# Limiting the relative-bias construction in gen_bias to the keys a query block can see

A Trainium2 kernel in Tile, reviewed for correctness before it was run.

## The reference

~~~python
import math
import jax, jax.numpy as jnp
from jax import lax
import numpy as np
D_MODEL = 2048
BATCH = 1
SEQ = 256
DEPTH = 1
BRANCH_WIDTH = 1024
N_BRANCH = 3
A_HEADS = 8
A_KV_HEADS = 2
A_HEAD_DIM = 128
A_WIDTH = A_HEADS * A_HEAD_DIM
IDX_HEADS = 16
IDX_DIM = 64
TOPK_MAX = 256
IDX_SCALE = (IDX_DIM ** -0.5) * (IDX_HEADS ** -0.5)
A_SCALE = A_HEAD_DIM ** -0.5
B_HEADS = 8
B_Q_RANK = 512
B_KV_RANK = 256
B_NOPE = 128
B_ROPE = 64
B_QK_DIM = B_NOPE + B_ROPE
B_V = 128
B_WIDTH = B_HEADS * B_V
B_SCALE = B_QK_DIM ** -0.5
ROPE_THETA = 10000.0
N_MEM = 256
C_HEADS = 4
C_HEAD_DIM = 256
C_WIDTH = C_HEADS * C_HEAD_DIM
C_SCALE = C_HEAD_DIM ** -0.5
REL_BUCKETS = 32
REL_MAX_DIST = 128
Q_BLOCK = 128
EPS = 1e-6
IN_SIZES = (
    A_WIDTH,
    A_KV_HEADS * A_HEAD_DIM,
    A_KV_HEADS * A_HEAD_DIM,
    A_WIDTH,
    IDX_HEADS * IDX_DIM,
    IDX_DIM,
    IDX_HEADS,
    B_Q_RANK,
    B_KV_RANK,
    B_ROPE,
    B_WIDTH,
    C_WIDTH,
    C_WIDTH,
    N_BRANCH * D_MODEL,
)
IN_WIDTH = int(sum(IN_SIZES))
IN_OFFSETS = [int(o) for o in np.cumsum(IN_SIZES)[:-1]]
def rms_norm(x, g):
    x32 = x.astype(jnp.float32)
    y = x32 * lax.rsqrt(jnp.mean(x32 * x32, axis=-1, keepdims=True) + EPS)
    return (y * g.astype(jnp.float32)).astype(x.dtype)
def apply_rope(x, cos, sin):
    x32 = x.astype(jnp.float32)
    half = x.shape[-1] // 2
    x1, x2 = x32[..., :half], x32[..., half:]
    return jnp.concatenate([x1 * cos - x2 * sin, x2 * cos + x1 * sin], axis=-1).astype(x.dtype)
def t5_bucket(dist):
    n = jnp.maximum(dist, 0)
    max_exact = REL_BUCKETS // 2
    nf = jnp.maximum(n, 1).astype(jnp.float32)
    large = max_exact + (jnp.log(nf / max_exact) / math.log(REL_MAX_DIST / max_exact)
                         * (REL_BUCKETS - max_exact)).astype(jnp.int32)
    large = jnp.minimum(large, REL_BUCKETS - 1)
    return jnp.where(n < max_exact, n, large)
_gather_rows = jax.vmap(lambda a, i: a[i])
def dsa_attention(q, k, v, q_idx, k_idx, w_idx, pos, rel_table):
    bsz, seq = q.shape[0], q.shape[1]
    topk = min(TOPK_MAX, seq // 4)
    n_blocks = seq // Q_BLOCK
    rep = A_HEADS // A_KV_HEADS
    key_ids = jnp.arange(seq)
    k_idx32 = k_idx.astype(jnp.float32)
    def block(i):
        start = i * Q_BLOCK
        qi = lax.dynamic_slice_in_dim(q_idx, start, Q_BLOCK, axis=1).astype(jnp.float32)
        wi = lax.dynamic_slice_in_dim(w_idx, start, Q_BLOCK, axis=1).astype(jnp.float32)
        qb = lax.dynamic_slice_in_dim(q, start, Q_BLOCK, axis=1)
        pq = lax.dynamic_slice_in_dim(pos, start, Q_BLOCK, axis=1)
        t_ids = start + jnp.arange(Q_BLOCK)
        causal = key_ids[None, :] <= t_ids[:, None]
        dots = jnp.einsum('bthd,bsd->bths', qi, k_idx32)
        score = jnp.einsum('bths,bth->bts', jax.nn.relu(dots), wi) * IDX_SCALE
        score = jnp.where(causal[None], score, -jnp.inf)
        _, sel = lax.top_k(score, topk)
        kg = _gather_rows(k, sel)
        vg = _gather_rows(v, sel)
        pk = _gather_rows(pos, sel)
        qg = qb.reshape(bsz, Q_BLOCK, A_KV_HEADS, rep, A_HEAD_DIM)
        logits = jnp.einsum('btgrd,btkgd->btgrk', qg, kg).astype(jnp.float32) * A_SCALE
        bias = rel_table[t5_bucket(pq[:, :, None] - pk)].astype(jnp.float32)
        bias = bias.reshape(bsz, Q_BLOCK, topk, A_KV_HEADS, rep).transpose(0, 1, 3, 4, 2)
        valid = sel <= t_ids[None, :, None]
        logits = jnp.where(valid[:, :, None, None, :], logits + bias, -jnp.inf)
        p = jax.nn.softmax(logits, axis=-1).astype(v.dtype)
        o = jnp.einsum('btgrk,btkgd->btgrd', p, vg)
        return o.reshape(bsz, Q_BLOCK, A_HEADS, A_HEAD_DIM)
    out = lax.map(block, jnp.arange(n_blocks))
    return jnp.moveaxis(out, 0, 1).reshape(bsz, seq, A_HEADS, A_HEAD_DIM)
def mla_attention(q, k, v):
    bsz, seq = q.shape[0], q.shape[1]
    n_blocks = seq // Q_BLOCK
    key_ids = jnp.arange(seq)
    def block(i):
        start = i * Q_BLOCK
        qb = lax.dynamic_slice_in_dim(q, start, Q_BLOCK, axis=1)
        logits = jnp.einsum('bthd,bshd->bhts', qb, k).astype(jnp.float32) * B_SCALE
        causal = key_ids[None, :] <= (start + jnp.arange(Q_BLOCK))[:, None]
        logits = jnp.where(causal, logits, -jnp.inf)
        p = jax.nn.softmax(logits, axis=-1).astype(v.dtype)
        return jnp.einsum('bhts,bshd->bthd', p, v)
    out = lax.map(block, jnp.arange(n_blocks))
    return jnp.moveaxis(out, 0, 1).reshape(bsz, seq, q.shape[2], v.shape[-1])
def memory_attention(q, k, v):
    logits = jnp.einsum('bshd,bmhd->bhsm', q, k).astype(jnp.float32) * C_SCALE
    p = jax.nn.softmax(logits, axis=-1).astype(v.dtype)
    return jnp.einsum('bhsm,bmhd->bshd', p, v)
def first_inputs(seed: int = 0) -> dict:
    key = jax.random.key(seed)
    ks = jax.random.split(key, 24)
    f32 = jnp.float32
    def nrm(k, shape, fan_in):
        return jax.random.normal(k, shape, f32) * (fan_in ** -0.5)
    def gain(k, shape):
        return 1.0 + 0.02 * jax.random.normal(k, shape, f32)
    x = jax.random.normal(ks[0], (BATCH, SEQ, D_MODEL), f32)
    mem = jax.random.normal(ks[1], (BATCH, N_MEM, D_MODEL), f32)
    positions = jnp.broadcast_to(jnp.arange(SEQ, dtype=jnp.int32)[None, :], (BATCH, SEQ))
    rel_bias = 0.5 * jax.random.normal(ks[2], (REL_BUCKETS, A_HEADS), f32)
    return {
        "x": x,
        "mem": mem,
        "positions": positions,
        "rel_bias": rel_bias,
        "norm_g": gain(ks[3], (DEPTH, D_MODEL)),
        "mem_norm_g": gain(ks[4], (DEPTH, D_MODEL)),
        "w_in": nrm(ks[5], (DEPTH, D_MODEL, IN_WIDTH), D_MODEL),
        "a_q_norm_g": gain(ks[6], (DEPTH, A_HEAD_DIM)),
        "a_k_norm_g": gain(ks[7], (DEPTH, A_HEAD_DIM)),
        "b_q_lat_norm_g": gain(ks[8], (DEPTH, B_Q_RANK)),
        "b_kv_lat_norm_g": gain(ks[9], (DEPTH, B_KV_RANK)),
        "w_b_uq": nrm(ks[10], (DEPTH, B_Q_RANK, B_HEADS * B_QK_DIM), B_Q_RANK),
        "w_b_ukv": nrm(ks[11], (DEPTH, B_KV_RANK, B_HEADS * (B_NOPE + B_V)), B_KV_RANK),
        "b_q_norm_g": gain(ks[12], (DEPTH, B_QK_DIM)),
        "b_k_norm_g": gain(ks[13], (DEPTH, B_QK_DIM)),
        "w_mem_kv": nrm(ks[14], (DEPTH, D_MODEL, 2 * C_WIDTH), D_MODEL),
        "c_q_norm_g": gain(ks[15], (DEPTH, C_HEAD_DIM)),
        "c_k_norm_g": gain(ks[16], (DEPTH, C_HEAD_DIM)),
        "w_branch": nrm(ks[17], (DEPTH, N_BRANCH, BRANCH_WIDTH, D_MODEL), BRANCH_WIDTH),
        "w_out": nrm(ks[18], (DEPTH, D_MODEL, D_MODEL), D_MODEL),
    }
def first_block(x, mem, positions, rel_bias, norm_g, mem_norm_g, w_in, a_q_norm_g, a_k_norm_g,
              b_q_lat_norm_g, b_kv_lat_norm_g, w_b_uq, w_b_ukv, b_q_norm_g, b_k_norm_g,
              w_mem_kv, c_q_norm_g, c_k_norm_g, w_branch, w_out):
    bsz, seq, d = x.shape
    n_mem = mem.shape[1]
    inv_freq = 1.0 / (ROPE_THETA ** (jnp.arange(0, B_ROPE, 2, dtype=jnp.float32) / B_ROPE))
    ang = positions.astype(jnp.float32)[..., None] * inv_freq
    cos = jnp.cos(ang)[:, :, None, :]
    sin = jnp.sin(ang)[:, :, None, :]
    for l in range(DEPTH):
        h = rms_norm(x, norm_g[l])
        proj = h @ w_in[l]
        (aq, ak, av, az, iq, ik, iw, bcq, bckv, bkpe, bz, cq, cz, gates) = jnp.split(
            proj, IN_OFFSETS, axis=-1)
        aq = rms_norm(aq.reshape(bsz, seq, A_HEADS, A_HEAD_DIM), a_q_norm_g[l])
        ak = rms_norm(ak.reshape(bsz, seq, A_KV_HEADS, A_HEAD_DIM), a_k_norm_g[l])
        av = av.reshape(bsz, seq, A_KV_HEADS, A_HEAD_DIM)
        iq = iq.reshape(bsz, seq, IDX_HEADS, IDX_DIM)
        o_a = dsa_attention(aq, ak, av, iq, ik, iw, positions, rel_bias).reshape(bsz, seq, A_WIDTH)
        qb = (rms_norm(bcq, b_q_lat_norm_g[l]) @ w_b_uq[l]).reshape(bsz, seq, B_HEADS, B_QK_DIM)
        qb = rms_norm(qb, b_q_norm_g[l])
        qb = jnp.concatenate([qb[..., :B_NOPE], apply_rope(qb[..., B_NOPE:], cos, sin)], axis=-1)
        kv = (rms_norm(bckv, b_kv_lat_norm_g[l]) @ w_b_ukv[l]).reshape(bsz, seq, B_HEADS, B_NOPE + B_V)
        k_nope, vb = kv[..., :B_NOPE], kv[..., B_NOPE:]
        k_pe = jnp.broadcast_to(bkpe[:, :, None, :], (bsz, seq, B_HEADS, B_ROPE))
        kb = rms_norm(jnp.concatenate([k_nope, k_pe], axis=-1), b_k_norm_g[l])
        kb = jnp.concatenate([kb[..., :B_NOPE], apply_rope(kb[..., B_NOPE:], cos, sin)], axis=-1)
        o_b = mla_attention(qb, kb, vb).reshape(bsz, seq, B_WIDTH)
        mkv = rms_norm(mem, mem_norm_g[l]) @ w_mem_kv[l]
        ck = rms_norm(mkv[..., :C_WIDTH].reshape(bsz, n_mem, C_HEADS, C_HEAD_DIM), c_k_norm_g[l])
        cv = mkv[..., C_WIDTH:].reshape(bsz, n_mem, C_HEADS, C_HEAD_DIM)
        cq = rms_norm(cq.reshape(bsz, seq, C_HEADS, C_HEAD_DIM), c_q_norm_g[l])
        o_c = memory_attention(cq, ck, cv).reshape(bsz, seq, C_WIDTH)
        u = jnp.stack([o_a * jax.nn.silu(az), o_b * jax.nn.silu(bz), o_c * jax.nn.silu(cz)],
                      axis=2)
        y_br = jnp.einsum('bsnw,nwd->bsnd', u, w_branch[l])
        g = jax.nn.sigmoid(gates.reshape(bsz, seq, N_BRANCH, d))
        merged = jnp.einsum('bsnd,bsnd->bsd', g, y_br)
        x = x + merged @ w_out[l]
    return x
D_HGRN = D_MODEL // 2
HGRN_HEAD_DIM = 128
HGRN_HEADS = D_HGRN // HGRN_HEAD_DIM
D_CONV = D_MODEL - D_HGRN
D_MIX = D_HGRN + D_CONV
CONV_WIDTH = 3
CHUNK = 64
D_FF = -(-8 * D_MODEL // (3 * 256)) * 256
SPLIT_SIZES = (D_HGRN, D_HGRN, D_HGRN, D_HGRN, D_HGRN, D_CONV, D_CONV, D_CONV)
D_IN_PROJ = sum(SPLIT_SIZES)
SPLIT_OFFSETS = [int(o) for o in np.cumsum(SPLIT_SIZES)[:-1]]
def _rmsnorm(x, w):
    x32 = x.astype(jnp.float32)
    y = x32 * lax.rsqrt(jnp.mean(x32 * x32, axis=-1, keepdims=True) + EPS)
    return (y * w.astype(jnp.float32)).astype(x.dtype)
def _lower_bounds(lb_param):
    c = jnp.cumsum(jax.nn.softmax(lb_param.astype(jnp.float32), axis=0), axis=0)
    return c - c[0:1]
def _chunk_recurrence(q, k, v, log_f):
    bsz, s, h, dk = q.shape
    dv = v.shape[-1]
    n = s // CHUNK
    def to_chunks(t):
        return t.reshape(bsz, n, CHUNK, h, t.shape[-1]).transpose(1, 0, 3, 2, 4)
    mask = jnp.tril(jnp.ones((CHUNK, CHUNK), dtype=bool))[:, :, None]
    def step(state, inp):
        qi, ki, vi, gi = inp
        b = jnp.cumsum(gi, axis=-2)
        o_inter = jnp.einsum('bhck,bhkv->bhcv', qi * jnp.exp(b), state)
        diff = b[..., :, None, :] - b[..., None, :, :]
        decay = jnp.exp(jnp.where(mask, diff, -jnp.inf))
        scores = jnp.einsum('bhtk,bhsk,bhtsk->bhts', qi, ki, decay)
        o_intra = jnp.einsum('bhts,bhsv->bhtv', scores, vi)
        b_last = b[..., -1:, :]
        new_state = state * jnp.exp(b_last)[..., 0, :, None] + jnp.einsum(
            'bhck,bhcv->bhkv', ki * jnp.exp(b_last - b), vi)
        return new_state, o_inter + o_intra
    state0 = jnp.zeros((bsz, h, dk, dv), jnp.float32)
    _, o = lax.scan(step, state0, (to_chunks(q), to_chunks(k), to_chunks(v), to_chunks(log_f)))
    return o.transpose(1, 0, 3, 2, 4).reshape(bsz, s, h, dv)
def _hgrn2_mixer(q_pre, fz_fwd, fz_bwd, i_pre, gate, lb_f, lb_b, norm_w):
    bsz, s, _ = q_pre.shape
    def heads(t):
        return t.reshape(bsz, s, HGRN_HEADS, HGRN_HEAD_DIM).astype(jnp.float32)
    q = jax.nn.silu(heads(q_pre))
    v = heads(i_pre)
    def gates(fz, lb):
        lb = lb.reshape(HGRN_HEADS, HGRN_HEAD_DIM)
        log_f = jnp.logaddexp(jnp.log(lb), jnp.log1p(-lb) + jax.nn.log_sigmoid(heads(fz)))
        return -jnp.expm1(log_f), log_f
    k_f, g_f = gates(fz_fwd, lb_f)
    k_b, g_b = gates(fz_bwd, lb_b)
    o_fwd = _chunk_recurrence(q, k_f, v, g_f)
    flip = lambda t: jnp.flip(t, axis=1)
    o_bwd = flip(_chunk_recurrence(flip(q), flip(k_b), flip(v), flip(g_b)))
    o = _rmsnorm(o_fwd + o_bwd, norm_w.reshape(HGRN_HEADS, HGRN_HEAD_DIM))
    o = o.reshape(bsz, s, D_HGRN) * jax.nn.silu(gate.astype(jnp.float32))
    return o.astype(q_pre.dtype)
def _short_conv_mixer(b_gate, c_gate, h, conv_w):
    u = c_gate * h
    rhs = conv_w[:, None, :].astype(u.dtype)
    y = lax.conv_general_dilated(u, rhs, window_strides=(1,), padding=((1, 1),),
                                 dimension_numbers=('NWC', 'WIO', 'NWC'),
                                 feature_group_count=D_CONV)
    return b_gate * y
def second_inputs(seed: int = 0) -> dict:
    key = jax.random.key(seed)
    ks = jax.random.split(key, 12)
    f32 = jnp.float32
    nrm = lambda k, shape, fan_in: jax.random.normal(k, shape, f32) * (fan_in ** -0.5)
    return {
        "x": jax.random.normal(ks[0], (BATCH, SEQ, D_MODEL), f32),
        "attn_norm_w": 1.0 + 0.02 * jax.random.normal(ks[1], (DEPTH, D_MODEL), f32),
        "w_in": nrm(ks[2], (DEPTH, D_MODEL, D_IN_PROJ), D_MODEL),
        "lb_fwd": 0.1 * jax.random.normal(ks[3], (DEPTH, D_HGRN), f32),
        "lb_bwd": 0.1 * jax.random.normal(ks[4], (DEPTH, D_HGRN), f32),
        "hgrn_norm_w": 1.0 + 0.02 * jax.random.normal(ks[5], (DEPTH, D_HGRN), f32),
        "conv_w": nrm(ks[6], (DEPTH, CONV_WIDTH, D_CONV), CONV_WIDTH),
        "w_out": nrm(ks[7], (DEPTH, D_MIX, D_MODEL), D_MIX),
        "ffn_norm_w": 1.0 + 0.02 * jax.random.normal(ks[8], (DEPTH, D_MODEL), f32),
        "w_gate_up": nrm(ks[9], (DEPTH, D_MODEL, 2 * D_FF), D_MODEL),
        "w_down": nrm(ks[10], (DEPTH, D_FF, D_MODEL), D_FF),
        "final_norm_w": 1.0 + 0.02 * jax.random.normal(ks[11], (D_MODEL,), f32),
    }
def second_block(x, attn_norm_w, w_in, lb_fwd, lb_bwd, hgrn_norm_w, conv_w, w_out,
              ffn_norm_w, w_gate_up, w_down, final_norm_w):
    lbs_f = _lower_bounds(lb_fwd)
    lbs_b = _lower_bounds(lb_bwd)
    for l in range(DEPTH):
        h = _rmsnorm(x, attn_norm_w[l])
        proj = jnp.einsum('bsd,de->bse', h, w_in[l])
        q_pre, fz_f, fz_b, i_pre, gate, b_gate, c_gate, h_conv = jnp.split(proj, SPLIT_OFFSETS, axis=-1)
        y_rec = _hgrn2_mixer(q_pre, fz_f, fz_b, i_pre, gate, lbs_f[l], lbs_b[l], hgrn_norm_w[l])
        y_conv = _short_conv_mixer(b_gate, c_gate, h_conv, conv_w[l])
        mixed = jnp.concatenate([y_rec, y_conv], axis=-1)
        x = x + jnp.einsum('bse,ed->bsd', mixed, w_out[l])
        h2 = _rmsnorm(x, ffn_norm_w[l])
        g, u = jnp.split(jnp.einsum('bsd,df->bsf', h2, w_gate_up[l]), 2, axis=-1)
        x = x + jnp.einsum('bsf,fd->bsd', jax.nn.silu(g) * u, w_down[l])
    return _rmsnorm(x, final_norm_w)
def setup_inputs(seed=0):
    out = dict(first_inputs(seed))
    for name, value in second_inputs(seed + 1).items():
        if name != "x":
            out[name + "_2"] = value
    return out
def reference(
    x, mem, positions, rel_bias, norm_g, mem_norm_g, w_in, a_q_norm_g, a_k_norm_g,
    b_q_lat_norm_g, b_kv_lat_norm_g, w_b_uq, w_b_ukv, b_q_norm_g, b_k_norm_g, w_mem_kv,
    c_q_norm_g, c_k_norm_g, w_branch, w_out, attn_norm_w_2, w_in_2, lb_fwd_2, lb_bwd_2,
    hgrn_norm_w_2, conv_w_2, w_out_2, ffn_norm_w_2, w_gate_up_2, w_down_2, final_norm_w_2,
):
    x = first_block(
        x, mem, positions, rel_bias, norm_g, mem_norm_g, w_in, a_q_norm_g, a_k_norm_g,
        b_q_lat_norm_g, b_kv_lat_norm_g, w_b_uq, w_b_ukv, b_q_norm_g, b_k_norm_g, w_mem_kv,
        c_q_norm_g, c_k_norm_g, w_branch, w_out,
    )
    return second_block(
        x, attn_norm_w_2, w_in_2, lb_fwd_2, lb_bwd_2, hgrn_norm_w_2, conv_w_2, w_out_2,
        ffn_norm_w_2, w_gate_up_2, w_down_2, final_norm_w_2,
    )
_drawn_inputs = setup_inputs
def setup_inputs(seed=0):
    import zlib
    import numpy as np
    out = dict(_drawn_inputs(seed))
    spreads = {}
    factors = {'norm_g': 3.949,
     'mem_norm_g': 8.0,
     'a_q_norm_g': 8.0,
     'a_k_norm_g': 8.0,
     'b_q_lat_norm_g': 8.0,
     'b_kv_lat_norm_g': 8.0,
     'b_q_norm_g': 8.0,
     'b_k_norm_g': 8.0,
     'c_q_norm_g': 8.0,
     'c_k_norm_g': 8.0,
     'hgrn_norm_w_2': 200.0,
     'ffn_norm_w_2': 83.983,
     'final_norm_w_2': 23.709,
     'rel_bias': 2.855,
     'attn_norm_w_2': 8.0}
    for name, (base, spread) in spreads.items():
        noise = np.random.default_rng([zlib.crc32(name.encode()), seed]).standard_normal(out[name].shape)
        drawn = base * np.exp(spread * noise) if base else spread * noise
        out[name] = __import__('jax').numpy.asarray(drawn.astype(out[name].dtype))
    for name, factor in factors.items():
        out[name] = (out[name] * factor).astype(out[name].dtype)
    return out
~~~

## The kernel before

This version passed the check below.

Parts that the change does not touch are left out, as marked.

~~~python
import math
from collections import deque
from contextlib import ExitStack
import numpy as np
import concourse.bass as bass
import concourse.tile as tile
from concourse import mybir
F32 = mybir.dt.float32
F32R = mybir.dt.float32r
I32 = mybir.dt.int32
AF = mybir.ActivationFunctionType
ALU = mybir.AluOpType
AX = mybir.AxisListType
P = 128
S = 256
D = 2048
EPS = 1e-6
NEG = 1e30
SENT = float(np.finfo(np.float32).min)
A_SCALE = 128 ** -0.5
B_SCALE = 192 ** -0.5
C_SCALE = 256 ** -0.5
IDX_SCALE = (64 ** -0.5) * (16 ** -0.5)
KG = 2
RAW = 4
LA = 3
NSLOT = 43
NQ = 3
WARM = 4
T2 = 5
RAMP = 6
# ... lines 32 to 34 left out
def shape_constants():
# ... lines 36 to 48 left out
    k5[:, 0] = np.tile(thr, 4)
# ... lines 50 to 53 left out
    c["k_freq"] = np.tile(inv.astype(np.float32)[None], (P, 1))
    return c
class Slots:
    def __init__(self, pool, n):
        self.pool, self.free, self.of = pool, deque(range(n)), {}
    def get(self, shape, dtype, name):
        assert self.free, f"no slot for {name}: " + " ".join(sorted(v[2] for v in self.of.values()))
        i = self.free.popleft()
        t = self.pool.tile([P, 1024], dtype, name=name, tag=f"u{i}")
# ... lines 63 to 86 left out
class Piece:
    w, first, last, then, needs, side, begin = None, False, False, False, (), True, None
class Chunk(Piece):
    def __init__(self, job, ks):
# ... lines 91 to 99 left out
    def prod(self, b, outs=None, tiles=range(2)):
# ... lines 101 to 104 left out
        for part in range(2):
# ... lines 106 to 108 left out
            for kk, k in enumerate(self.ks):
                hi, lo = self.job.xk(k)
                for t in tiles:
                    x, y = hi[:, t * P:(t + 1) * P], lo[:, t * P:(t + 1) * P]
                    if part == 0:
                        b.nc.tensor.matmul(outs[t], x, self.wh[:, kk], start=self.first and kk == 0, stop=False)
                        b.nc.tensor.matmul(outs[t], y, self.wh[:, kk], start=False, stop=False)
                    else:
                        b.nc.tensor.matmul(outs[t], x, self.wl[:, kk], start=False, stop=self.last and kk == len(self.ks) - 1)
    def done(self, b):
        b.slots.put(self.wh, self.wl)
# ... lines 120 to 141 left out
class PairChunk(Chunk):
# ... lines 143 to 145 left out
    def prod(self, b):
# ... lines 147 to 150 left out
        for part in range(2):
            for kk, k in enumerate(self.ks):
                hi, lo = self.job.xk(k)
                for t in range(2):
                    x, y = hi[:, t * P:(t + 1) * P], lo[:, t * P:(t + 1) * P]
                    if part == 0:
                        b.nc.tensor.matmul(outs[t], x, self.wh[:, kk], start=self.first and kk == 0 and t == 1, stop=False)
                        b.nc.tensor.matmul(outs[t], y, self.wh[:, kk], start=False, stop=False)
                    else:
                        b.nc.tensor.matmul(outs[t], x, self.wl[:, kk], start=False, stop=self.last and kk == len(self.ks) - 1)
    def done(self, b):
        b.slots.put(self.wh, self.wl)
# ... lines 163 to 177 left out
class QuadPart(Piece):
# ... lines 179 to 204 left out
    def prod(self, b):
# ... lines 206 to 208 left out
        for j, n in enumerate(self.names):
# ... lines 210 to 212 left out
            end = self.last and n in ("P1", "P5", "P6", "P7")
            b.nc.tensor.matmul(P_[n], h, self.wh[:, j], start=self.first, stop=False)
            b.nc.tensor.matmul(P_[n], l, self.wh[:, j], start=False, stop=False)
            b.nc.tensor.matmul(P_[n], h, self.wl[:, j], start=False, stop=end)
    def done(self, b):
        b.slots.put(self.wh, self.wl)
        if self.last:
            P_ = self.pair.p
# ... lines 221 to 236 left out
class Builder:
    def __init__(self, nc, tc, I, out, ctx):
        self.nc, self.tc, self.I, self.out = nc, tc, I, out
        pool = lambda name, bufs, **k: ctx.enter_context(tc.tile_pool(name=name, bufs=bufs, **k))
# ... lines 241 to 258 left out
    def tt(self, out, a, b, op, eng="v"):
        self.debt[eng] += self.cols(out) * (1.04e-3 if eng == "v" else 2.3e-3) + 0.08
        (self.nc.vector if eng == "v" else self.nc.gpsimd).tensor_tensor(out, a, b, op=op)
    def ts(self, out, a, s1, s2=None, op0=ALU.mult, op1=None, eng="v"):
        self.debt[eng] += self.cols(out) * 1.04e-3 + 0.08
        k = {} if op1 is None else {"op1": op1}
        (self.nc.vector if eng == "v" else self.nc.gpsimd).tensor_scalar(out, a, s1, s2, op0=op0, **k)
    def stt(self, out, a, s, b, op0, op1):
        self.debt["v"] += self.cols(out) * 1.04e-3 + 0.08
        self.nc.vector.scalar_tensor_tensor(out, a, s, b, op0=op0, op1=op1)
    def red(self, out, in_, op=ALU.add, negate=None):
        self.debt["v"] += self.cols(in_) * 1.04e-3 + 0.08
        k = {} if negate is None else {"negate": negate}
        self.nc.vector.tensor_reduce(out, in_, axis=AX.X, op=op, **k)
    def copy(self, out, in_, eng="v"):
        if eng == "a":
            self.act(out, in_)
        else:
            self.debt["v"] += self.cols(out) * 1.04e-3 + 0.08
            self.nc.vector.tensor_copy(out, in_)
    def mm(self, out, lhsT, rhs, start=True, stop=True):
        self.debt["p"] += self.cols(rhs) * 1.67e-3
        self.nc.tensor.matmul(out, lhsT, rhs, start=start, stop=stop)
    def mm3(self, out, a, b, start=True, stop=True):
        self.mm(out, a[0], b[0], start, False)
        self.mm(out, a[1], b[0], False, False)
        self.mm(out, a[0], b[1], False, stop)
    def split(self, hi, lo, src, g=None):
        if g is None:
# ... lines 288 to 296 left out
    def bank(self, i, name):
        return self.pps.tile([P, 512], F32, name=name, tag=f"b{i}")
# ... lines 299 to 313 left out
    def lo(self, src, wh):
        wl = self.slots.get(src.shape, F32R, "wl")
        self.nc.vector.tensor_tensor(wl, src, wh.bitcast(F32), op=ALU.subtract)
        return wl
    def drop(self, raw):
        self.slots.put(raw)
        self.live -= 1
    def work(self, shape, name, dtype=F32, bufs=None):
        if bufs is None and math.prod(shape[1:]) == 512:
            t = self.pw.tile([P, 512], dtype, name=name, tag="t2", bufs=T2)
# ... lines 324 to 328 left out
        return self.pw.tile(shape, dtype, name=name, tag=name, **({} if bufs is None else {"bufs": bufs}))
    def const(self, shape, name, dtype=F32):
        return self.pc.tile(shape, dtype, name=name, tag=name)
    def rstd(self, out, ss, width):
# ... lines 333 to 336 left out
        self.nc.gpsimd.tensor_tensor(out, t, self.cneg[:, :n], op=ALU.pow)
    def add(self, gen, urgent=False):
        (self.urgent if urgent else self.lanes).append([gen, 0])
    def done(self, ev):
        self.events.add(ev)
    def wait(self, *evs):
        while not all(e in self.events for e in evs):
            yield 1
    def _advance(self, lane):
# ... lines 346 to 353 left out
        except StopIteration:
            return False
    def side(self, force=False):
        self.urgent = [l for l in self.urgent if self._advance(l)]
        for l in list(self.lanes):
# ... lines 359 to 362 left out
        for e, s in (("a", 1.5), ("v", 1.4), ("g", 2.6), ("p", 9.0)):
            self.debt[e] = max(0.0, self.debt[e] - s)
    def force(self, ev):
        n = 0
        while ev not in self.events:
            self.side(True)
            n += 1
            assert n < 3000, f"{ev} never comes"
    def load(self):
        d = self.nd
# ... lines 373 to 407 left out
    def drive(self):
# ... lines 409 to 414 left out
        for i, p in enumerate(self.all):
# ... lines 416 to 418 left out
            if type(p) is Chunk and p.job.evac is None:
                break
            for ev in p.needs:
                self.force(ev)
            p.prod(self)
            p.done(self)
            if p.side:
                self.side()
        for t in range(2):
# ... lines 428 to 432 left out
            self.finish(t)
    def gen_T(self, src, hi, lo, g=None, ev=None, free=(), nk=4, pause=False):
        def trs(b):
            p = self.ps()
# ... lines 437 to 462 left out
        if free:
            self.slots.put(*free)
        if ev:
            self.done(ev)
    def evac_scaled(self, dst, rs):
        def f(pts):
# ... lines 469 to 483 left out
    def attend(self, rounds):
        st = {}
        def s0(r):
            L = self.ps().rearrange("p (j s) -> p j s", j=2)
# ... lines 488 to 520 left out
        def s4(r):
            (ph, pl), nst, dv = r.pop("PTs"), r["ns"] // P, r["dv"]
            o = self.ps()[:, :2 * dv].rearrange("p (j d) -> p j d", j=2)
            for j in range(2):
                for b in range(nst):
                    if pl is None:
                        self.mm(o[:, j, :], ph[:, j, b, :], r["v"](j, b), b == 0, b == nst - 1)
                    else:
                        self.mm3(o[:, j, :], (ph[:, j, b, :], pl[:, j, b, :]), r["v"](j, b), b == 0, b == nst - 1)
            r["O"] = o
        def s5(r):
            o, dv = r.pop("O"), r["dv"]
            rs = self.work([P, 2], "rsum")
            self.nc.vector.reciprocal(rs, r.pop("sm"))
            self.tt(r["out"], o, rs.unsqueeze(2).to_broadcast([P, 2, dv]), ALU.mult)
        read, make = ((s5, 5), (s3, 3), (s1, 1)), ((s4, 4), (s2, 2), (s0, 0))
# ... lines 537 to 543 left out
    def constants(self):
# ... lines 545 to 549 left out
        self.cneg = self.const([P, 16], "cneg")
        nc.vector.memset(self.cneg, -0.5)
        self.vT0 = self.const([P, 16], "vT0")
    def constants2(self):
# ... lines 554 to 580 left out
        rel = self.const([P, 2, 8], "rel")
        nc.vector.memset(rel, 0.0)
        for b in range(4):
            nc.gpsimd.dma_start(rel[32 * b:32 * b + 32, 0, :], I["rel_bias"])
# ... lines 585 to 593 left out
        self.vT = self.const([P, nr], "vT")
        self.copy(self.vT, p[:, :nr])
        c = self.vcol
        self.gaq = self.const([P, 1], "gaq")
# ... lines 598 to 611 left out
        posf = self.const([P, 2], "posf")
        self.copy(posf, posc)
        ang = tmp[:, 768:832].rearrange("p (a b) -> p a b", a=2)
        for t in range(2):
# ... lines 616 to 649 left out
        hi_i, lo_i = tmi[:, 256:512], tmi[:, 512:768]
        self.nc.vector.tensor_scalar(hi_i, posb, 12, None, op0=ALU.arith_shift_right)
        self.nc.vector.tensor_scalar(lo_i, posb, 4095, None, op0=ALU.bitwise_and)
        self.posS = self.const([P, 256], "posS")
        plo = tmp[:, 256:512]
        self.copy(self.posS, hi_i)
        self.copy(plo, lo_i)
        h0, l0 = self.const([P, 1], "h0"), self.const([P, 1], "l0")
        self.copy(h0, self.posS[:, 0:1])
        self.copy(l0, plo[:, 0:1])
        self.ts(self.posS, self.posS, h0, 4096.0, ALU.subtract, ALU.mult)
        self.ts(plo, plo, l0, None, ALU.subtract)
        self.tt(self.posS, self.posS, plo, ALU.add)
        yield 1
        sel = tmp[:, 512:768].rearrange("p (g f) -> p g f", f=4)
        self.tt(sel, self.posS.rearrange("p (g f) -> p g f", f=4), self.k5[:, 1:5].unsqueeze(1).to_broadcast([P, 64, 4]), ALU.mult)
        self.ptile = self.const([P, 64], "ptile")
        self.red(self.ptile, sel)
        self.ts(self.ptile, self.ptile, self.k5[:, 0:1], None, ALU.subtract)
        dl = self.const([P, 8], "dl")
        self.tt(dl, rel[:, 0, :], rel[:, 1, :], ALU.subtract)
        db = tmp[:, 0:224]
        self.nc.vector.memset(db, 0.0)
        self.tt(db[:, 96:128].rearrange("p (a b) -> p a b", a=4), dl.unsqueeze(1).to_broadcast([P, 4, 8]),
                self.k5[:, 1:5].unsqueeze(2).to_broadcast([P, 4, 8]), ALU.mult)
        self.dbt = self.slots.get([P, 2, 224], F32R, "dbt")
        self.dbh, self.dbl = self.dbt[:, 0, :], self.dbt[:, 1, :]
        self.copy(self.dbh, db)
        self.tt(self.dbl, db, self.dbh.bitcast(F32), ALU.subtract)
        self.slots.put(tmp, tmi)
        self.done("bucket")
    def warm(self):
        z = self.work([P, 512], "warm")
        self.nc.vector.memset(z, 0.0)
        self.zero = z
        self.busy(WARM)
        y = self.work([P, 512], "warm")
        self.act(y[:, :8], z[:, :8], AF.Square)
    def busy(self, n):
        p = self.ps()
        for _ in range(n):
            self.nc.tensor.matmul(p[:, :256], self.zero[:, :P], self.zero[:, :256], start=True, stop=True)
    def gains0(self):
        p = self.ps()
        self.nc.tensor.transpose(p[:, :16], self.vr0[:16], self.ident[:16, :16])
        self.copy(self.vT0, p[:, :16])
        self.slots.put(self.vr0)
    def gen_in(self, src, name, g0, r, hs, ls, at, every):
        tiles = [self.slots.get([P, 2, 512], F32, f"{name}{c}") for c in range(4)]
        def load(c):
            if c == 0 and at < 0:
                half = lambda h: self.nc.sync.dma_start(tiles[0][:, :, h * 256:(h + 1) * 256],
                                                        src[:, h * 256:(h + 1) * 256].rearrange("(b p) n -> p b n", p=P))
                half(0)
                self.second = lambda: half(1)
                self.done(f"{name}L{c}")
                return
            self.nc.sync.dma_start(tiles[c], src[:, c * 512:(c + 1) * 512].rearrange("(b p) n -> p b n", p=P))
            self.done(f"{name}L{c}")
        if at < 0:
            load(0)
        for c in range(1 if at < 0 else 0, 4):
            self.pre.setdefault(max(at, 0) + every * c, []).append(lambda c=c: load(c))
        yield 0
        ss = self.const([P, 2, 4], f"ss_{name}")
        for c in range(4):
            t = tiles[c]
            yield from self.wait(f"{name}L{c}")
            yield from self.gen_T(lambda b, j: t[:, b, j * P:(j + 1) * P], hs[c], ls[c],
                                  g=lambda j: (self.vT0 if g0 is None else self.vT)[:, (g0 or 0) + 4 * c + j:(g0 or 0) + 4 * c + j + 1], ev=f"{name}T{c}", pause=at < 0 and c == 0)
            yield 1
            for b in range(2):
                sq = self.work([P, 768], "sq", bufs=1)[:, :512]
                self.act(sq, t[:, b, :], AF.Square, accum_out=ss[:, b, c:c + 1])
            self.slots.put(t)
        s2 = self.const([P, 2], f"s2_{name}")
        self.red(s2, ss)
        self.rstd(r, s2, D)
        self.done(f"r_{name}")
    def gen_cT(self, blk, tag, g, dst, ev):
        ss = self.work([P, 2, 2], "ss4", bufs=4)
        for t in range(2):
            self.head_ss(ss[:, t, :], blk[:, t, :].rearrange("p (h w) -> p h w", h=2), 2, 256)
            yield 1
        rs = self.work([P, 2, 2], "rs4", bufs=4)
        self.rstd(rs.rearrange("p a b -> p (a b)"), ss.rearrange("p a b -> p (a b)"), 256)
        for t in range(2):
            v = blk[:, t, :].rearrange("p (h w) -> p h w", h=2)
            self.tt(v, v, rs[:, t, :].unsqueeze(2).to_broadcast([P, 2, 256]), ALU.mult, "g")
        yield 3
        banks = []
        for b in range(2):
            p = self.ps()
            for jj in range(2):
                for t in range(2):
                    self.tr(p[:, jj * 256 + t * P:jj * 256 + (t + 1) * P], blk[:, t, (2 * b + jj) * P:(2 * b + jj + 1) * P])
            banks.append(p)
        self.slots.put(blk)
        yield 1
        for b, p in enumerate(banks):
            for d in range(2):
                self.split(dst[0][:, 2 * b + d, :], dst[1][:, 2 * b + d, :], p[:, 256 * d:256 * d + 256], g[:, d:d + 1])
        self.done(ev)
    def gen_C(self):
        sl = self.slots
        yield from self.wait("vT")
        pair = lambda n: (sl.get([P, 4, 256], F32R, n + "h"), sl.get([P, 4, 256], F32R, n + "l"))
        self.o["c"] = []
        for b in range(2):
            yield from self.wait(f"ck{b}")
            kT = pair(f"ckT{b}")
            yield from self.gen_cT(self.ck[b], f"k{b}", self.gck, kT, f"ckT{b}")
            yield from self.wait(f"cq{b}")
            qT = pair(f"cqT{b}")
            yield from self.gen_cT(self.cq[b], f"q{b}", self.gcq, qT, f"cqT{b}")
            v = pair(f"cv{b}")
            cv = self.cv[b].rearrange("p a b -> p (a b)")
            for i in range(2):
                part = lambda x: x.rearrange("p a b -> p (a b)")[:, 512 * i:512 * i + 512]
                self.split(part(v[0]), part(v[1]), cv[:, 512 * i:512 * i + 512])
                yield 1
            sl.put(self.cv[b])
            vv = [x.rearrange("p a b -> p (a b)").rearrange("p (s n) -> p s n", s=2) for x in v]
            o = sl.get([P, 2, 512], F32, f"oc{b}")
            self.o["c"].append(o)
            rounds = []
            for t in range(2):
                def logits(L, t=t):
                    for j in range(2):
                        for d in range(2):
                            self.mm3(L[:, j, :], [x[:, 2 * j + d, t * P:(t + 1) * P] for x in qT], [x[:, 2 * j + d, :] for x in kT], d == 0, d == 1)
                rounds.append(dict(logits=logits, ns=256, add=None, dv=256,
                                   v=lambda j, st: [x[:, st, j * 256:(j + 1) * 256] for x in vv],
                                   out=o[:, t, :].rearrange("p (j d) -> p j d", j=2)))
            yield from self.attend(rounds)
            sl.put(*kT, *qT, *v)
        self.done("o_c")
    def gen_bias(self):
        yield from self.wait("bucket")
        sl = self.slots
        self.bias = [sl.get([P, 8, P], F32, "bias0"), sl.get([P, 4, 256], F32, "bias1a"), sl.get([P, 4, 256], F32, "bias1b")]
        nc = self.nc
        dram = [self.pd.tile([8 * P, P * (i + 1)], F32, name=f"biasd{i}", tag=f"biasd{i}") for i in range(2)]
        def steps(u):
            tt, ng = (0, 4) if u < 2 else (1, 2)
            ns = P * (tt + 1)
            ms = [sl.get([P, 2, 512], F32R, "stepm") for _ in range(2)]
            g0 = 32 * tt + 4 * (u - 2 * tt) * ng
            thr = self.ptile[:, g0:g0 + 4 * ng].rearrange("p (i j) -> p j i", j=4)
            pos = self.posS[:, :ns].unsqueeze(1).to_broadcast([P, ng, ns])
            for j in range(4):
                self.tt(ms[j // 2][:, j % 2, :].rearrange("p (i s) -> p i s", i=ng), pos,
                        thr[:, j, :].unsqueeze(2).to_broadcast([P, ng, ns]), ALU.is_le)
            return ms
        m = steps(0)
        for u in range(6):
            tt, ng = (0, 4) if u < 2 else (1, 2)
            yield 3
            p = self.ps()
            for j in range(4):
                w = slice(96 - 32 * j, 224 - 32 * j)
                self.mm(p, self.dbh[:, w], m[j // 2][:, j % 2, :], j == 0, False)
                self.mm(p, self.dbl[:, w], m[j // 2][:, j % 2, :], False, j == 3)
            sl.put(*m)
            m = steps(u + 1) if u < 5 else None
            yield 1
            e = self.work([P, 512], "bev")
            self.copy(e, p, "a" if u % 2 else "v")
            g0 = (u - 2 * tt) * ng
            nc.gpsimd.dma_start(dram[tt][P * g0:P * (g0 + ng), :].rearrange("(g p) s -> p g s", p=P), e.rearrange("p (g s) -> p g s", g=ng))
            if u in (1, 5):
                v = dram[tt].rearrange("(t h) s -> t h s", h=8)
                if tt == 0:
                    nc.gpsimd.dma_start(self.bias[0], v)
                else:
                    for q in range(2):
                        nc.gpsimd.dma_start(self.bias[1 + q], v[:, 4 * q:4 * q + 4, :])
        sl.put(self.dbt)
        self.done("bias")
    def gen_index(self):
        sl = self.slots
        yield from self.wait("ikw")
        ikd = self.work([P, 2, 2, 64], "ikd", bufs=1)
        self.copy(ikd, self.mA[:, :, 0:64].unsqueeze(2).to_broadcast([P, 2, 2, 64]))
        iw = self.const([P, 2, 16], "iw")
        self.ts(iw, self.mA[:, :, 64:80], IDX_SCALE)
        yield 1
        p = self.ps()
        for t in range(2):
            self.tr(p[:, t * P:(t + 1) * P], ikd[:, t, :, :].rearrange("p a b -> p (a b)"))
        yield 1
        ikt = sl.get([P, 2, 256], F32R, "ikT")
        self.nc.vector.memset(ikt[64:128, 1, :].bitcast(F32), 0.0)
        self.act(ikt[:, 0, :], p[:, :256])
        self.tt(ikt[0:64, 1, :], p[0:64, :256], ikt[0:64, 0, :].bitcast(F32), ALU.subtract)
        yield from self.wait("iq1")
        iqT = []
        for b in range(2):
            banks = []
            for q in range(2):
                p = self.ps()
                for jj in range(2):
                    for t in range(2):
                        self.tr(p[:, jj * 256 + t * P:jj * 256 + (t + 1) * P], self.iq[b][:, t, (2 * q + jj) * P:(2 * q + jj + 1) * P])
                banks.append(p)
            sl.put(self.iq[b])
            yield 1
            for q, p in enumerate(banks):
                x = sl.get([P, 2, 2, 256], F32R, f"iqT{b}{q}")
                iqT.append(x)
                for e in range(2):
                    src = p[64 * e:64 * e + 64].rearrange("p (a t) -> p a t", a=2)
                    self.act(x[0:64, :, e, :], src)
                    self.tt(x[64:128, :, e, :], src, x[0:64, :, e, :].bitcast(F32), ALU.subtract)
                yield 1
        ct = self.ctile
        accs = [ct[:, 384:512], ct[:, 512:768]]
        for tt in (1, 0):
            ns, acc = P * (tt + 1), accs[tt]
            cm = self.cm3[:, :P] if tt == 0 else self.cm3[:, P:]
            nh = 512 // ns
            groups = [list(range(q, q + nh)) for q in range(0, 16, nh)]
            first = [True]
            def s0(r):
                p = self.ps().rearrange("p (j s) -> p j s", j=nh)
                for i, h in enumerate(r["h"]):
                    x = iqT[h // 4][:, (h // 2) % 2, h % 2, tt * P:(tt + 1) * P]
                    self.mm(p[:, i, :], x, ikt[:, 0, :ns], True, False)
                    self.mm(p[:, i, :], x, ikt[:, 1, :ns], False, True)
                r["p"] = p
            def s1(r):
                z = self.work([P, 512], "relu")
                self.act(z, r.pop("p").rearrange("p j s -> p (j s)"), AF.Relu)
                r["z"] = z.rearrange("p (j s) -> p j s", j=nh)
            def s2(r):
                z = r.pop("z")
                for i, h in enumerate(r["h"]):
                    self.stt(acc, z[:, i, :], iw[:, tt, h:h + 1], cm if first[0] else acc, ALU.mult, ALU.add)
                    first[0] = False
            rounds = [dict(h=g) for g in groups]
            for n in range(len(rounds) + 2):
                for i, f in ((2, s2), (1, s1), (0, s0)):
                    if 0 <= n - i < len(rounds):
                        f(rounds[n - i])
                yield 1
        sl.put(*iqT, ikt)
        self.am = {}
        for r in range(8):
            for tt in (1, 0):
                m8 = self.work([P, 8], "m8", bufs=4)
                self.nc.vector.max(m8, accs[tt])
                self.nc.vector.match_replace(accs[tt], in_to_replace=m8, in_values=accs[tt], imm_value=SENT)
                self.debt["v"] += 0.34 * (tt + 1)
            yield 1
        for tt in (1, 0):
            acc = accs[tt]
            self.am[tt] = ct[:, 0:P] if tt == 0 else ct[:, P:384]
            self.ts(self.am[tt], acc, SENT, -1.0, ALU.is_equal, ALU.add)
            self.stt(self.am[tt], self.am[tt], NEG, self.causal[:, :P] if tt == 0 else self.causal[:, P:], ALU.mult, ALU.add)
        self.done("sel")
    def gen_head128(self, blk, nh, dst, g, off=0):
        ss = self.work([P, 2, 4], "ss8", bufs=4)
        for t in range(2):
            self.head_ss(ss[:, t, :nh], blk[:, t, off:off + nh * P].rearrange("p (h w) -> p h w", h=nh), nh, P)
            yield 1
        rs = self.work([P, 2, 4], "rs8", bufs=4)
        for t in range(2):
            self.rstd(rs[:, t, :nh], ss[:, t, :nh], P)
        for t in range(2):
            v = blk[:, t, off:off + nh * P].rearrange("p (h w) -> p h w", h=nh)
            self.tt(v, v, rs[:, t, :nh].unsqueeze(2).to_broadcast([P, nh, P]), ALU.mult, "g")
        yield 4
        banks = []
        for b in range(nh // 2):
            p = self.ps()
            for jj in range(2):
                for t in range(2):
                    c = off + (2 * b + jj) * P
                    self.tr(p[:, jj * 256 + t * P:jj * 256 + (t + 1) * P], blk[:, t, c:c + P])
            banks.append(p)
        yield 1
        for b, p in enumerate(banks):
            d = dst[:, 2 * b:2 * b + 2, :].rearrange("p a b -> p (a b)")
            if b % 2:
                self.ts(d, p, g)
            else:
                self.act(d, p, AF.Copy, scale=g)
    def gen_A(self):
        sl = self.slots
        yield from self.gen_index()
        yield from self.wait("vT", "akav")
        kT = sl.get([P, 2, 256], F32, "akT")
        yield from self.gen_head128(self.akav, 2, kT, self.gak)
        qT = []
        for b in range(2):
            yield from self.wait(f"aq{b}")
            qT.append(sl.get([P, 4, 256], F32, f"aqT{b}"))
            yield from self.gen_head128(self.aq[b], 4, qT[b], self.gaq[:, 0:1])
            sl.put(self.aq[b])
        yield from self.wait("bias")
        for i, x in enumerate(self.bias):
            ns = P if i == 0 else 256
            nh = 8 if i == 0 else 4
            for h in range(0, nh, 4):
                self.tt(x[:, h:h + 4, :], x[:, h:h + 4, :], self.am[min(i, 1)].unsqueeze(1).to_broadcast([P, 4, ns]), ALU.add, "g")
                yield 1
        yield 2
        self.o["a"] = [sl.get([P, 2, 512], F32, f"oa{b}") for b in range(2)]
        rounds = []
        for b in range(2):
            for t in range(2):
                for q in range(2):
                    def logits(L, b=b, t=t, q=q):
                        ns = P * (t + 1)
                        for j in range(2):
                            h = 2 * q + j
                            self.mm(L[:, j, :ns], qT[b][:, h, t * P:(t + 1) * P], kT[:, b, :ns])
                    rounds.append(dict(logits=logits, ns=P * (t + 1), dv=P,
                                       add=self.bias[0][:, 4 * b + 2 * q:4 * b + 2 * q + 2, :] if t == 0 else self.bias[1 + b][:, 2 * q:2 * q + 2, :],
# ... lines 969 to 973 left out
    def gen_lat(self):
# ... lines 975 to 979 left out
        yield from self.gen_T(lambda t, j: mA[:, t, 80 + j * P:80 + (j + 1) * P] if j < 3 else mB[:, t, :P],
                              self.lqh, self.lql, g=lambda j: self.vT[:, gl + j:gl + j + 1], ev="latq")
        yield from self.gen_T(lambda t, j: mB[:, t, (1 + j) * P:(2 + j) * P], self.lkh, self.lkl,
                              g=lambda j: self.vT[:, gk + j:gk + j + 1], ev="latk", nk=2)
        sq = self.const([P, 2, 2], "sslat")
        skv = self.const([P, 2], "sskv")
# ... lines 986 to 1020 left out
    def gen_B_half(self, half, ct, sw, bc):
# ... lines 1022 to 1058 left out
        kpl = sl.get([P, 4, 256], F32R, "bkpl")
        self.nc.vector.memset(kpl[64:128].bitcast(F32), 0.0)
        for i in range(2):
            b = 2 * half + i
# ... lines 1063 to 1094 left out
        for i in range(2):
            for t in range(2):
                def logits(L, i=i, t=t):
                    ns = P * (t + 1)
                    for j in range(2):
                        h = 2 * i + j
                        c = slice(t * P, (t + 1) * P)
                        self.mm(L[:, j, :ns], qn[:, h, c], kn[:, h, :ns], True, False)
                        self.mm(L[:, j, :ns], qp[:, h, c], kp[:, h, :ns], False, False)
                        self.mm(L[:, j, :ns], qp[:, h, c], kpl[:, h, :ns], False, True)
                rounds.append(dict(logits=logits, ns=P * (t + 1), dv=P,
                                   add=(self.causal[:, :P] if t == 0 else self.causal[:, P:]).unsqueeze(1).to_broadcast([P, 2, P * (t + 1)]),
# ... lines 1107 to 1110 left out
    def block1(self):
# ... lines 1112 to 1141 left out
        jobs = self.jobs
        def block(store, ev, shape, rs, need=None):
            def evac(pts):
                if need:
                    self.force(need)
                t = sl.get(shape, F32, ev)
                store.append(t)
                self.evac_scaled(t, rs)(pts)
                self.done(ev)
            return evac
        self.ck, self.cv, self.ckT, self.cqT, self.cq = [], [], [], [], []
# ... lines 1153 to 1189 left out
        def z_evac(n, b):
            def evac(pts):
# ... lines 1192 to 1199 left out
                def later():
                    yield 2
                    yield from self.gen_T(lambda t, j: o[:, t, j * P:(j + 1) * P], h, l, ev=f"u{n}{b}", free=(o,))
                self.add(later(), urgent=True)
            return evac
# ... lines 1205 to 1215 left out
        def y_evac(cb, n):
            def evac(pts):
# ... lines 1218 to 1231 left out
                if n == 2:
                    h, l = sl.get([P, 4, 256], F32R, f"mgh{cb}"), sl.get([P, 4, 256], F32R, f"mgl{cb}")
                    mT[cb] = (h, l)
                    def later():
                        yield 1 if cb == 3 else 2
                        yield from self.gen_T(lambda t, j: m[:, t, j * P:(j + 1) * P], h, l, ev=f"mT{cb}", free=(m,))
                    self.add(later(), urgent=True)
                if cb == 3:
# ... lines 1240 to 1304 left out
    def x_next(self, x, cb, ssp, r, store, g, name):
# ... lines 1306 to 1308 left out
        def later():
            yield 2
            yield from self.gen_T(lambda t, j: x[:, t, j * P:(j + 1) * P], h, l, g=g, ev=f"{name}{cb}")
            for t in range(2):
                sq = self.work([P, 768], "sq", bufs=1)[:, :512]
# ... lines 1314 to 1341 left out
    def gen_hgrn(self, hf):
# ... lines 1343 to 1345 left out
        Q, K = sl.get([P, 4, 256], F32, f"hQ{hf}"), sl.get([P, 4, 256], F32, f"hK{hf}")
# ... lines 1347 to 1384 left out
        for b in range(2):
# ... lines 1386 to 1389 left out
            yield 1
            self.copy(q[:, 2 * b:2 * b + 2, :].rearrange("p a b -> p (a b)"), p, "a" if b else "v")
        sl.put(z)
        (PfX, RKf), (RbX, PKb) = arr["f"], arr["b"]
# ... lines 1394 to 1401 left out
        def scores(q_):
            out = []
            for t in range(2):
                p = self.ps().rearrange("p (h t) -> p h t", h=4)
                for h in range(4):
                    self.mm(p[:, h, :], K[:, h, t * P:(t + 1) * P], q_[:, h, t * P:(t + 1) * P])
                out.append(p)
            return out
        ps = scores(q)
        yield 1
        for t in range(2):
            self.copy(sc[:, t], ps[t], "a" if t else "v")
        off = None
        for li in range(8):
# ... lines 1416 to 1424 left out
            if li < 7:
# ... lines 1426 to 1433 left out
                for t in range(2):
                    self.debt["v"] += 0.6
                    self.nc.vector.copy_predicated(sc[:, t], self.levels[:, li, :].unsqueeze(1).to_broadcast([P, 4, P]), ps[t])
            else:
                yield 2
# ... lines 1439 to 1441 left out
                for t in range(2):
                    p = self.ps().rearrange("p (h t) -> p h t", h=4)
                    for h in range(4):
                        self.mm(p[:, h, :], K[:, h, (1 - t) * P:(2 - t) * P], Q[:, h, t * P:(t + 1) * P])
                    ps.append(p)
                yield 1
                for t in range(2):
                    self.copy(off[:, t], ps[t], "a" if t else "v")
                sl.put(Q, K)
        yield from self.wait(f"hv{hf}")
# ... lines 1452 to 1454 left out
        for t in range(2):
            p = self.ps().rearrange("p (h d) -> p h d", h=4)
            for h in range(4):
                self.mm(p[:, h, :], sc[:, t, h, :], v[:, t, h * P:(h + 1) * P], True, False)
                self.mm(p[:, h, :], off[:, t, h, :], v[:, 1 - t, h * P:(h + 1) * P], False, True)
            ps.append(p)
        sl.put(sc, off, v)
# ... lines 1462 to 1465 left out
        for t in range(2):
            self.copy(o[:, t, :], ps[t].rearrange("p h d -> p (h d)"), "a" if t else "v")
        ss, rs = self.work([P, 2, 4], "ss8", bufs=4), self.work([P, 2, 4], "rs8", bufs=4)
        for t in range(2):
# ... lines 1470 to 1476 left out
    def gen_conv(self, hf):
# ... lines 1478 to 1490 left out
        for b, p in enumerate(banks):
            self.copy(uT[:, 2 * b:2 * b + 2, :].rearrange("p a b -> p (a b)"), p, "a" if b else "v")
        sl.put(u)
        y = sl.get([P, 4, 256], F32, f"cy{hf}")
# ... lines 1495 to 1522 left out
    def block2(self):
# ... lines 1524 to 1565 left out
        def g_evac(hf):
            def evac(pts):
# ... lines 1568 to 1576 left out
                def later():
                    yield 2
                    yield from self.gen_T(lambda t, j: o[:, t, j * P:(j + 1) * P], h, l, g=lambda j: self.vT[:, c + j:c + j + 1],
                                          ev=f"mix{hf}", free=(o,))
                self.add(later(), urgent=True)
                if hf == 1:
# ... lines 1583 to 1760 left out
_INS = ["x", "mem", "positions", "rel_bias", "norm_g", "mem_norm_g", "w_in", "a_q_norm_g", "a_k_norm_g",
# ... lines 1762 to 1764 left out
_OUT = (1, 256, 2048)
def kernel(**inputs):
    import concourse.bacc as bacc
    from concourse.bass_utils import run_bass_kernel_spmd as run
    nc = bacc.Bacc("TRN2", target_bir_lowering=False, num_devices=1)
    arrays, I = {}, {}
    for name in _INS:
# ... lines 1772 to 1774 left out
    for key, a in arrays.items():
        ap = nc.dram_tensor(key, a.shape, mybir.dt.from_np(a.dtype), kind="ExternalInput").ap()
# ... lines 1777 to 1780 left out
    out = nc.dram_tensor("out_0_dram", _OUT, F32, kind="ExternalOutput").ap()
# ... lines 1782 to 1786 left out
~~~

## The change

The relative-position bias is built from step masks that are multiplied by bucket differences, one block of 64 or 32 queries at a time. Keys later than the last query of a block are masked by causality anyway. The change therefore builds masks and runs matmuls only over the first `seen[u]` keys of each block, and fills the remaining bias columns with zero before the block goes to DRAM. This takes work off VectorE and TensorE without changing the layout that the attention reads.

~~~diff
--- before.py
+++ after.py
@@ -789,33 +789,38 @@
         sl = self.slots
         self.bias = [sl.get([P, 8, P], F32, "bias0"), sl.get([P, 4, 256], F32, "bias1a"), sl.get([P, 4, 256], F32, "bias1b")]
         nc = self.nc
         dram = [self.pd.tile([8 * P, P * (i + 1)], F32, name=f"biasd{i}", tag=f"biasd{i}") for i in range(2)]
+        seen = [64, 128, 160, 192, 224, 256]
         def steps(u):
             tt, ng = (0, 4) if u < 2 else (1, 2)
-            ns = P * (tt + 1)
+            ns = seen[u]
             ms = [sl.get([P, 2, 512], F32R, "stepm") for _ in range(2)]
             g0 = 32 * tt + 4 * (u - 2 * tt) * ng
             thr = self.ptile[:, g0:g0 + 4 * ng].rearrange("p (i j) -> p j i", j=4)
             pos = self.posS[:, :ns].unsqueeze(1).to_broadcast([P, ng, ns])
             for j in range(4):
-                self.tt(ms[j // 2][:, j % 2, :].rearrange("p (i s) -> p i s", i=ng), pos,
+                self.tt(ms[j // 2][:, j % 2, :ng * ns].rearrange("p (i s) -> p i s", i=ng), pos,
                         thr[:, j, :].unsqueeze(2).to_broadcast([P, ng, ns]), ALU.is_le)
             return ms
         m = steps(0)
         for u in range(6):
             tt, ng = (0, 4) if u < 2 else (1, 2)
             yield 3
-            p = self.ps()
+            n = ng * seen[u]
+            p = self.ps()[:, :n]
             for j in range(4):
                 w = slice(96 - 32 * j, 224 - 32 * j)
-                self.mm(p, self.dbh[:, w], m[j // 2][:, j % 2, :], j == 0, False)
-                self.mm(p, self.dbl[:, w], m[j // 2][:, j % 2, :], False, j == 3)
+                self.mm(p, self.dbh[:, w], m[j // 2][:, j % 2, :n], j == 0, False)
+                self.mm(p, self.dbl[:, w], m[j // 2][:, j % 2, :n], False, j == 3)
             sl.put(*m)
             m = steps(u + 1) if u < 5 else None
             yield 1
             e = self.work([P, 512], "bev")
-            self.copy(e, p, "a" if u % 2 else "v")
+            ev = e.rearrange("p (g s) -> p g s", g=ng)
+            if n < 512:
+                nc.vector.memset(ev[:, :, seen[u]:], 0.0)
+            self.copy(ev[:, :, :seen[u]], p.rearrange("p (g s) -> p g s", g=ng), "a" if u % 2 else "v")
             g0 = (u - 2 * tt) * ng
             nc.gpsimd.dma_start(dram[tt][P * g0:P * (g0 + ng), :].rearrange("(g p) s -> p g s", p=P), e.rearrange("p (g s) -> p g s", g=ng))
             if u in (1, 5):
                 v = dram[tt].rearrange("(t h) s -> t h s", h=8)
~~~

## The check

The check is the build for the chip, then a run in the instruction-level simulator with its race detector on. The run must end, and the outputs must be finite and agree with the reference within bounds. The ways it can end:

A. it passes
B. a data race: two accesses to the same memory (SBUF, PSUM or DRAM) that nothing orders, a PSUM bank conflict among them
C. a semaphore race: a wait that different increments can meet, or an increment or clear that is not ordered with a wait and can change what the wait sees
D. deadlock or hang: instructions wait on each other for ever, whether the build finds the cycle, the simulator stops, or the run times out
E. NaN or inf turns up in an output or on the way
F. wrong values: finite, but they differ from the reference by more than the check allows
G. a read of memory that was never written or still holds another tile's data, or an access out of bounds
H. the build refuses the kernel: no space, an operand or instruction that the hardware rules do not allow, or a check of the builder such as low-precision accumulation
I. the chip stops the program with an error

## The review, before the run

**Are the key limits right?** The column base is `g0 = 32 * tt + 4 * (u - 2 * tt) * ng`, and each `ptile` column covers four queries.
- u=0 starts at column 0 and covers queries 0–63. u=1 starts at 16 and covers 64–127.
- u=2..5 start at 32, 40, 48 and 56 and cover 128–159, 160–191, 192–223 and 224–255.
- The highest query plus one is 64, 128, 160, 192, 224, 256, exactly `seen`.

Causality goes by index, and `posS[:, :ns]` is also sliced by index, so no visible key is lost.

**What happens to the zeroed columns?** `gen_A` adds `self.am`, made as `(is_equal - 1) * NEG + causal`. The reference also masks every future key through `valid`. The bias there only has to be finite and small against `NEG`, and 0.0 is. The top-k selection reads `accs`, not the bias.

**Shapes.** `n = ng * seen[u]` gives 256, 512, 320, 384, 448, 512.
- Mask writes use `:ng * ns` and matmul reads use `:n`, the same extent, so the unwritten tail of `stepm` is never read.
- The packed stride in `m` and `p` is `seen[u]`. The stride in `ev` is 128 for `ng=4` and 256 for `ng=2`. The copy views `p` as `(g s)` with `g=ng` and writes `ev[:, :, :seen[u]]`, so the row pitch is corrected there.
- The DMA still sends the whole of `e` to the same DRAM rows.

**Uninitialised reads.** For u=0, 2, 3, 4 the memset covers `seen[u]:` and the copy covers the rest. For u=1 and 5, `n` is 512 and the copy fills `e`. All of `e` is written before the DMA, and all of `dram[tt]` before the reload.

**PSUM.** The output is at most 512 fp32, one bank, as the Trainium skill's PSUM page requires. `start` is set only on the first of eight matmuls (`j == 0`), and all eight write the same `n` columns. The evacuation reads only those columns. The narrower widths are multiples of 64. The index matmuls already run at 128 columns on F32R operands, so width is no new rule to break.

**Ordering.** In u=0, 2 and 4, memset and copy are both on VectorE. In u=3, VectorE zeroes columns 192–255 of each group and ScalarE fills 0–191. The regions are disjoint, and the dependency tracking makes the DMA wait for both writers. Tiles with two writing engines already exist: `ikt` has a VectorE memset, a ScalarE fill and a VectorE subtraction. `steps(u + 1)` may take slots just put back by `sl.put(*m)`; the tracked release covers that, as before.

**Slots of tag `t2`.** The memset is now the first write of `e` and does not depend on `p`, so it can take a buffer earlier. The matmuls that the copy waits for come earlier in code and first writes of a tag keep code order, so this likely makes no cycle. The number of `t2` tiles is unchanged.

**Operand rules.** The memset is fp32 in SBUF on a three-dimensional pattern. The copy takes one PSUM input and writes fp32 to SBUF. No GpSimd instruction touches PSUM.

**Least trusted place.** `tt`, `mm` and `copy` charge `debt` by column count, and that appears to steer when lanes advance. VectorE mask debt falls by about 2.7 over the six blocks: 1.06, 0.80, 0.53 and 0.27 for u=0, 2, 3 and 4. TensorE debt falls by about 8.5. Each `side()` drains 1.4 and 9.0, so lanes may shift by a piece or two. The 43 slots are guarded by `assert self.free`, and a shifted interleaving could raise the peak. The lines that decide the advance are not shown, so this cannot be closed fully. The shift is small, and `gen_bias` itself asks for no more slots than before.

Chances: A 83%, B 2%, C 1%, D 3%, E 1%, F 3%, G 2%, H 5%, I 0%.

Forecast: A.

## The result

The version passed the check. It also gave the right result on a Trainium2 chip.

## Which parts matter

Each of these was run through the same check:

- the change without its part at lines 801 to 801 (from `self.tt(ms[j // 2][:, j % 2, :].rearrange("p (i s) -> p i s", i=ng), p`) of the kernel before: was refused by the build ("AssertionError: tensor_tensor free size mismatch: AP[0] has 512 elements per partition, AP[1] has 256 elements per partition /   line 351, in _advance: r = next(lane[0]) /   line 805, in gen_bias: m = steps(0)")
- the change without its part at lines 817 to 817 (from `self.copy(e, p, "a" if u % 2 else "v")`) of the kernel before: was refused by the build ("AssertionError: tensor_copy free size mismatch: AP[0] has 512 elements per partition, AP[1] has 256 elements per partition /   line 361, in side: if not self._advance(l): /   line 351, in _advance: r = next(lane[0])")

## Why

**Key limits.** `sel` groups positions with `f=4`, so a `ptile` column covers four queries. The column base `32 * tt + 4 * (u - 2 * tt) * ng` gives 0, 16, 32, 40, 48, 56. With 16, 16, 8, 8, 8 and 8 columns per block, the last queries are 63, 127, 159, 191, 223 and 255.

The DRAM side agrees. Each group of 128 rows is 16 queries by 8 heads, so blocks of four or two groups hold 64 or 32 queries. `seen = [64, 128, 160, 192, 224, 256]` is therefore the last query plus one. A smaller entry would leave visible keys with bias 0 and could give wrong values without any shape error (not run).

**The zeroed columns.** These keys lie after every query of the block. `gen_A` adds `self.am`, which carries `self.causal`. The reference masks them through `valid`, whatever their bias, so a finite filler that is small against `NEG` is enough. If the causal term is of the order of `NEG`, fp32 would absorb any ordinary bias there. Its definition lies in lines left out, but the pass agrees with this.

**Three extents that must agree.** The mask write takes `:ng * ns`. The matmuls read `:n` and write `self.ps()[:, :n]`. The evacuation reads `p` in groups of `seen[u]`.

The runs show how the build guards this. With the old mask write, it refuses at `m = steps(0)`: 512 elements of output against 256 of `pos`. With the old `self.copy(e, p, ...)`, it refuses with 512 against 256. Only u=0 has `n` = 256, so that is the first block.

**The pitch.** The assertion counts elements, not strides. Groups lie `seen[u]` apart in `p` and 128 or 256 apart in `e`. The copy into `ev[:, :, :seen[u]]` converts one to the other. A flat copy into `e[:, :n]` would match in size and, in the blocks where `n` is below 512, put every group after the first at the wrong columns (not run).

**Uninitialised reads.** The DMA still sends all of `e`. The guard `if n < 512` fires for u=0, 2, 3 and 4, and the memset covers exactly what the copy leaves. Without it the DMA would read columns never written, or bytes of an earlier tile in that slot (not run). The tail of `stepm` is likewise unwritten in those blocks, and stopping the matmuls at `:n` keeps it unread.

**Order.** In u=3 VectorE zeroes and ScalarE copies into the same tile, in disjoint columns. In u=0, 2 and 4 both writers are on VectorE. Tile makes the DMA wait for each writer, and the race detector found nothing. In these four blocks the memset is now the first write of `e`, so its `t2` slot can be taken before the matmuls end. Holders of that tag come earlier in code order, and the build found no cycle.

**PSUM.** One block uses at most 512 fp32 columns, which is one bank. `start` is set only at `j == 0`, and all eight matmuls write the same `n` columns.

**Not settled.** The smaller `debt` charges may move other lanes. That no slot ran out is shown for this build only, by `assert self.free` not firing. The runs give no timing, so the saving is not shown. Nothing tests the memset, the values of `seen` or the pitch separately.

## On a chip

The version also gave the right result on a Trainium2 chip. That is evidence for that run alone: the Trainium skill's PSUM page says that colliding readers near the edge of the overlap window can get wrong data without the error being raised. Here the code relies on Tile's ordering of the matmuls and the evacuation, and how far one chip run covers other timings is not shown.

## The review in hindsight

The forecast was right. The step that decided it was the count of queries per block, set against `seen`, together with the remark "so the row pitch is corrected there": the review saw that `p` is packed at `seen[u]` while `e` keeps 128 or 256. It also closed the unwritten tails of `stepm`, by equal extents, and of `e`, block by block. The two runs with a part left out confirm that the extents are tied together, at the 256 columns it computed for u=0.

One small omission lies in the place it trusted least. It counted the fall in `debt` from the masks (about 2.7) and the matmuls (about 8.5), but not from the copy. `self.copy` on VectorE also charges by columns of its output, and u=0, 2 and 4 shrink by 256, 192 and 64, about 0.53 more. The new memset goes through `nc.vector.memset` directly and is charged nothing. Both were visible in the printed code. Neither changes the forecast: the counted VectorE fall becomes about 3.2 over the six blocks, a little over two of the drains of 1.4 in `side()`.

## What to carry to other kernels

When a change narrows the width of work inside buffers whose layout stays fixed, list for every buffer the columns written and the columns read, for every trip. Check the group pitch apart from the element count: the build refused mismatched sizes here, but its message compares only elements per partition. Where a full-width reader such as a DMA remains, find the instruction that fills the part no longer computed, and show that the filler is masked later.
